# A change to a kernel

A Trainium2 kernel in raw Bass. Each change is traced through the code before it is run; then its result is given, and at the end why.

## The inputs

From the reference program:

~~~python
D_MODEL = 1024
BATCH = 1
SEQ = 512
DEPTH = 1
GRID_W = 64
CTX_LEN = 256
N_MIXERS = 4
N_MOD = 6
EPS = 1e-6
FFN_HIDDEN = -(-8 * D_MODEL // (3 * 256)) * 256
GLA_HEADS = 4
GLA_QK = D_MODEL // 2
GLA_VD = D_MODEL
GLA_DK = GLA_QK // GLA_HEADS
GLA_DV = GLA_VD // GLA_HEADS
GLA_RANK = 16
GLA_GATE_NORM = 16.0
GLA_CHUNK = 64
GLA_IN = 2 * GLA_QK + GLA_VD + D_MODEL + 2 * GLA_RANK
HY_SHORT = 3
HY_BANDS = 16
HY_EMB = 1 + 2 * HY_BANDS
HY_FILTER_DIM = 64
HY_DECAY_TARGET = 1e-2
HY_FAST_DECAY = 0.3
HY_SLOW_DECAY = 1.5
ML_HEADS = 4
ML_INNER = 2 * D_MODEL
ML_DH = ML_INNER // ML_HEADS
ML_BLOCK = 4
ML_NBLOCKS = ML_INNER // ML_BLOCK
ML_CONV = 3
ML_CHUNK = 64
S5_GROUP = 16
S5_GROUPS = D_MODEL // S5_GROUP
S5_STATE = 64
S5_DT_MIN = 1e-3
S5_DT_MAX = 1e-1
N_GLA = (DEPTH + 3) // N_MIXERS
N_HY = (DEPTH + 2) // N_MIXERS
N_ML = (DEPTH + 1) // N_MIXERS
N_S5 = DEPTH // N_MIXERS
MIX_WIDTH = D_MODEL
POOL_WIDTH = MIX_WIDTH // 2
POOL_WINDOWS = (2, 4, 8, 16)
RET_HEADS = 4
def setup_inputs(seed=0):
    out = dict(first_inputs(seed))
    for name, value in second_inputs(seed + 1).items():
        if name != "x":
            out[name + "_2"] = value
    return out
def setup_inputs(seed=0):
    import zlib
    import numpy as np
    out = dict(_drawn_inputs(seed))
    spreads = {}
    factors = {'gla_norm_g': 5.065,
     'ffn1_norm_2': 3.046,
     'pool_scale_2': 2.761,
     'ret_norm_2': 4.333,
     'ffn2_norm_2': 3.824}
    for name, (base, spread) in spreads.items():
        noise = np.random.default_rng([zlib.crc32(name.encode()), seed]).standard_normal(out[name].shape)
        drawn = base * np.exp(spread * noise) if base else spread * noise
        out[name] = jnp.asarray(drawn.astype(out[name].dtype))
    for name, factor in factors.items():
        out[name] = (out[name] * factor).astype(out[name].dtype)
    return out
~~~

## The kernel

This version passes the check below. Parts that the changes do not touch are left out, as marked.

~~~python
from contextlib import ExitStack, contextmanager
import numpy as np
import concourse.bass as bass
from concourse import mybir
ALU = mybir.AluOpType
ACT = mybir.ActivationFunctionType
F32 = mybir.dt.float32
F32R = mybir.dt.float32r
U32 = mybir.dt.uint32
P = 128
D = 1024
T = 512
TC = 256
KD = D // P
F = 2816
KF = F // P
UC = 256
CPU = UC // P
UNIT = KD * UC
EPS = 1e-6
HG = 4
# ... lines 22 to 33 left out
for _name, _w in (("c", 2 * KD), ("mod_b", 6 * KD), ("norm_g", 4 * KD), ("b_gate", 2 * HG), ("gla_g", 2),
# ... lines 35 to 39 left out
GATE_ORDER = [d * HG + h for h in range(HG) for d in range(2)]
ROOT_BANKS = (4, 5, 6, 3)
LAG = 3
class Counts:
# ... lines 44 to 55 left out
    def next(self, sem, more=1):
        self.expect(sem, more)
        return self.now(sem)
# ... lines 59 to 62 left out
    def loop(self, turns, per):
        start = dict(self.n)
        with self.eng.Fori(0, turns) as i:
            self.i, self.per = i, per
            yield i
            self.i = None
        for sem, n in self.n.items():
            grown = n - start.get(sem, 0)
            assert grown == per.get(sem, 0), (str(sem), grown, per.get(sem, 0))
            self.n[sem] = start.get(sem, 0) + turns * grown
        self.per = {}
def build(nc, a):
    with ExitStack() as ctx:
# ... lines 76 to 92 left out
        KB = 1024
        base = nc.sbuf_base
        top[0] = (base + 31) // 32 * 32
        w_raw = [place(f"w_raw{s}", [P, KD, UC]) for s in range(2)]
        w_hi = [place(f"w_hi{s}", [P, KD, UC], F32R) for s in range(2)]
        w_lo = [place(f"w_lo{s}", [P, KD, UC], F32R) for s in range(2)]
# ... lines 99 to 101 left out
        a_hi = place("a_hi", [P, KD, T], F32R, act_at)
        a_lo = place("a_lo", [P, KD, T], F32R, act_at + 16 * KB)
# ... lines 104 to 107 left out
        mod_w = [place(f"mod_w{n}", [P, KD, UC], F32, at) for n, at in
                 enumerate([act_at + 8 * KB * n for n in range(4)] + [big + n * KB for n in (8, 16, 40, 56)])]
        kT = place("kT", [P, HG, T], F32, big)
        cT = place("cT", [P, KD, TC], F32, big)
        kcT = place("kcT", [P, HG, TC], F32, big + 8 * KB)
        vc = [place(f"vc{s}", [P, 2, DV], F32, big + (12 + 2 * s) * KB) for s in range(2)]
        qT = place("qT", [P, HG, T], F32, big + 16 * KB)
# ... lines 115 to 121 left out
        G = place("G", [P, 2 * HG, T], F32, big + 40 * KB)
        ke_tok = [place(f"ke_tok{n}", [P, PAIRS, DK], F32, big + (40 + 2 * n) * KB) for n in range(8)]
        o_sq = [place(f"o_sq{n}", [P, T], F32, big + (40 + 2 * n) * KB) for n in range(8)]
        Gc = place("Gc", [P, 2 * HG, TC], F32, big + 56 * KB)
# ... lines 126 to 129 left out
        sr = place("sr", [P, KD, T], F32, big + 64 * KB)
        cst = place("cst", [P, 2 * HG, DV], F32, big + 80 * KB)
# ... lines 132 to 147 left out
        tmp = [place(f"tmp{s}", [P, T]) for s in range(4)]
# ... lines 149 to 153 left out
        sq_sum, sq_pool = dec_k[0][0], dec_k[0][2]
# ... lines 155 to 157 left out
        mod = place("mod", [P, 6 * KD, 2])
        gain = place("gain", [P, 5, KD])
        end16 = place("end16", [P, HG])
# ... lines 161 to 168 left out
        bank = [ctx.enter_context(nc.psum_tensor(f"bank{b}", [P, T], F32)) for b in range(8)]
# ... lines 170 to 178 left out
        mod_loaded, mod_used = sem("mod_tile_loaded"), sem("mod_tile_used")
# ... lines 180 to 187 left out
        scaled, norm_hi, norm_lo = sem("norm_scaled"), sem("norm_hi_done"), sem("norm_lo_done")
# ... lines 189 to 195 left out
        act_step, dve_step = sem("act_step"), sem("dve_step")
# ... lines 197 to 199 left out
        silu_r, r_copied = sem("silu_r_done"), sem("r_copied")
# ... lines 201 to 207 left out
        sums_ready, roots_ready = sem("square_sums_ready"), sem("roots_spread")
# ... lines 209 to 218 left out
        def col(name, j=0, n=1):
            return cols[:, COLS[name] + j:COLS[name] + j + n]
        def flat(t):
            return t[:].rearrange("p a b -> p (a b)")
        def spread(ap, axis, shape):
            return ap.unsqueeze(axis).to_broadcast(shape)
        def head_of(n):
            return n // 2, n % 2, (n % 2) * HG + n // 2
# ... lines 227 to 230 left out
        def _(sp):
# ... lines 232 to 236 left out
            def load(s, src, width=UNIT):
                sp.wait_ge(hi_done[s], cnt.next(hi_done[s]))
                sp.wait_ge(lo_done[s], cnt.next(lo_done[s]))
                sp.dma_start(flat(w_raw[s])[:, 0:width], src).then_inc(raw_loaded[s], 16)
            def load_tile(j):
                if j:
                    sp.wait_ge(mod_used, cnt.next(mod_used))
                sp.dma_start(flat(mod_raw), a["mod25"][j]).then_inc(mod_loaded, 16)
            for n in range(8):
                sp.dma_start(flat(mod_w[n]), a["mod01"][n]).then_inc(mod_w_loaded[n], 16)
                if n == 3:
                    sp.dma_start(small_raw[:], a["rank_w"]).then_inc(rank_loaded, 16)
            for n in range(2):
                sp.dma_start(flat(w_raw[n]), a["gla_in"][n]).then_inc(raw_loaded[n], 16)
            sp.dma_start(masks[:], a["masks"]).then_inc(masks_loaded, 16)
            sp.dma_start(reset[:], a["reset"]).then_inc(masks_loaded, 16)
            load_tile(0)
            for n in range(16):
                if n + 2 < 16:
                    m = n + 2
                    load(m % 2, a["gla_in"][m] if m < 12 else a["gla_out"][m - 12])
                load_tile(2 * n + 1)
                if n < 15:
                    load_tile(2 * n + 2)
            def ffn(w_in, w_out):
                both = {x[s]: 1 for x in (hi_done, lo_done) for s in range(2)}
                with cnt.loop(F // UC, both) as i:
                    for s in range(2):
                        load(s, w_in[bass.ds(i * 2 + s, 1)].rearrange("u p w -> p (u w)"))
                with cnt.loop(D // UC, {x: 2 for x in both}) as i:
                    for j, (k0, k1) in enumerate(OUT_PARTS):
                        src = w_out[bass.ds(i, 1), :, k0 * UC:k1 * UC].rearrange("u p w -> p (u w)")
                        load(j % 2, src, (k1 - k0) * UC)
            ffn(a["ffn0_in"], a["ffn0_out"])
            ffn(a["ffn1_in"], a["ffn1_out"])
            for n in range(10):
                load(n % 2, a["mix_in"][n])
                if n == 1:
                    sp.wait_ge(pair_out[1], 6)
                    for dst, name in ((trig, "trig"), (decay, "decay"), (pool_w, "pool_w"), (pool_n, "pool_n")):
                        sp.dma_start(dst[:], a[name]).then_inc(mix_loaded, 16)
            for n in range(4):
                load(n % 2, a["mix_out"][n])
            ffn(a["ffn2_in"], a["ffn2_out"])
            for m in range(KD):
# ... lines 282 to 285 left out
        def _(pool):
# ... lines 287 to 291 left out
            def add_squares(j, chunks):
                for c in range(CPU):
# ... lines 294 to 303 left out
                    nc.gpsimd.tensor_tensor(sq_sum[:], sq_sum[:], sq_pool[:], ALU.add).then_inc(sum_step, 1)
# ... lines 305 to 308 left out
            for m in range(KD):
                pool.wait_ge(y_scaled, KD + m + 1)
                nc.gpsimd.tensor_tensor(xT[:, m], xT[:, m], y_ffn[:, m], ALU.add).then_inc(x_added, 1)
# ... lines 312 to 316 left out
            with cnt.loop(2, {chunk_done: 2, pair_out[0]: 1, pair_out[1]: 1, sum_step: 4, pool_squared: 4}) as i:
                for j in range(2):
                    add_squares(j, [bass.ds(i * 4 + (2 * j + c), 1) for c in range(CPU)])
# ... lines 320 to 327 left out
        def _(pe):
# ... lines 329 to 342 left out
            def mod_tile(j):
                pe.wait_ge(mod_loaded, cnt.next(mod_loaded, 16))
                for k in range(KD):
                    m = mm(bank[7][:, j:j + 1], mod_raw[:, k], sc[:, k, 0:1], k == 0, k == KD - 1)
                m.then_inc(mod_used, 1)
            def unit(s, banks, acts, by_chunk=None, says=None, tile=None, roots_to=None, streamed=False):
                pe.wait_ge(lo_done[s], cnt.next(lo_done[s]))
                for b in banks:
                    take(b)
                order = [(k, c) for k in range(KD) for c in range(CPU)] if by_chunk else \
                        [(k, c) for c in range(CPU) for k in range(KD)]
                for k, c in order:
                    if by_chunk is norm_lo and c == 0:
                        pe.wait_ge(norm_lo, cnt.next(norm_lo))
                    if by_chunk is mixed_lo and c == 0 and k >= KD - HR:
                        pe.wait_ge(mixed_lo, cnt.upto(mixed_lo, k + 1))
                    m = mm3(bank[banks[c]][:], weights(s, k, c), (acts[0][:, k], acts[1][:, k]), k == 0, k == KD - 1)
                    if k == KD - 1:
                        m.then_inc(says or ready[banks[c]], 1)
                    if tile is not None and order.index((k, c)) == KD - 1:
                        mod_tile(tile)
                    if roots_to is not None and order.index((k, c)) == KD - 1:
                        broadcast(roots_to, T, tmp[3], roots_spread)
                    if streamed and c == CPU - 1:
                        pe.wait_ge(sq_streamed, cnt.next(sq_streamed))
                        m = token_sums(5, 0, tmp[k % 2], T, k == 0, k == KD - 1)
                        m.then_inc(sq_stream_used if k < KD - 1 else sums_ready, 1)
            def token_sums(b, col0, src, n, first, last):
                for j in range(n // P):
                    m = mm(bank[b][:, col0 + j:col0 + j + 1], src[:, j * P:(j + 1) * P], ones[:, 0:1], first and j == 0, last)
                return m
# ... lines 374 to 381 stand in the diff
            def stats_summed(b):
                token_sums(b, 0, sq_sum, T, True, True).then_inc(sums_ready, 1)
                broadcast(b, T, tmp[3])
            pe.wait_ge(const_set, 3)
            stats_streamed(6, T)
            stats_streamed(5, TC)
            broadcast(6, T, tmp[3])
            broadcast(5, TC, dec_k[0][2])
# ... lines 390 to 398 left out
            for b, n, parts in ((3, T, (a_hi, a_lo)), (4, TC, (hc_hi, hc_lo))):
                for k in range(KD):
                    pe.wait_ge(norm_lo, cnt.next(norm_lo))
# ... lines 402 to 404 left out
            def gla_unit(n, banks, cx):
                s = n % 2
                unit(s, banks, (a_hi, a_lo), tile=2 * n)
# ... lines 408 to 414 left out
                mod_tile(2 * n + 1)
# ... lines 416 to 444 left out
            def v_unit(h):
# ... lines 446 to 451 left out
                for b, tiles, parts in ((0, (0, 1), (a_hi, a_lo)), (1, (2, 3), (a_hi, a_lo)), (2, (0, 1), (hc_hi, hc_lo))):
                    if b == 1:
                        mod_tile(8 + 2 * h)
                    take(b)
                    for j, t in enumerate(tiles):
# ... lines 457 to 461 left out
                mod_tile(9 + 2 * h)
# ... lines 463 to 472 left out
            for h in range(HG):
                v_unit(h)
            for n in range(4):
                unit(n % 2, ((0, 1), (3, 4))[n % 2], (a_hi, a_lo), tile=16 + 2 * n)
                mod_tile(17 + 2 * n)
            filled[7] = True
            filled[3] = filled[4] = False
            def scores(n):
                qd, kd, ke = dec_k[n % 2]
                pe.wait_ge(dec_done, cnt.next(dec_done, 3))
                if n == 0:
                    pe.wait_ge(r_copied, cnt.next(r_copied))
# ... lines 485 to 491 left out
            def scan(n):
# ... lines 493 to 535 left out
                if n + 1 < 2 * HG:
                    scores(n + 1)
                pe.wait_ge(state_done, cnt.next(state_done))
                inter(NCH - 1)
            scores(0)
            for n in range(2 * HG):
                scan(n)
            pe.wait_ge(o_summed, cnt.next(o_summed, HG))
            for h in range(HG):
                m = token_sums(4, PAIRS * h, tmp[h], T, True, True)
# ... lines 546 to 560 stand in the diff
                filled[b] = False
            double_norm()
            def ffn(scaled=True, streamed=False, final=False):
                gate_free, up_free = (gate_scaled, up_scaled) if scaled else (silu_done, gated)
                def group(first=False):
                    if cnt.has(gate_free):
                        pe.wait_ge(gate_free, cnt.now(gate_free))
                    unit(0, (0, 1), (a_hi, a_lo), norm_lo if first else None, silu_in, streamed=first and streamed)
                    cnt.expect(gate_free, CPU)
                    if first and scaled and not streamed:
                        pe.wait_ge(sum_step, cnt.next(sum_step, KD))
                        token_sums(5, 0, sq_sum, T, True, True).then_inc(sums_ready, 1)
                    if cnt.has(up_free):
                        pe.wait_ge(up_free, cnt.now(up_free))
                    unit(1, (2, 3), (a_hi, a_lo), None, up_ready, roots_to=5 if first and scaled else None)
                    cnt.expect(up_free, CPU)
                    if scaled:
                        cnt.expect(gated, CPU)
                    filled[0] = filled[1] = filled[2] = filled[3] = False
                def out_body():
                    for j in range(2):
                        pe.wait_ge(pair_out[j], cnt.now(pair_out[j]))
                        for q, (k0, k1) in enumerate(OUT_PARTS):
                            s = q % 2
                            pe.wait_ge(lo_done[s], cnt.next(lo_done[s]))
                            if k1 == KF:
                                pe.wait_ge(gated, cnt.now(gated))
                            for c in range(CPU):
                                b = 4 + 2 * j + c
                                for k in range(k0, k1):
                                    m = mm3(bank[b][:], weights(s, k - k0, c), (g_hi[:, k], g_lo[:, k]), k == 0, k == KF - 1)
                                if k1 == KF:
                                    m.then_inc(out_ready, 1)
                            if k1 < KF:
                                m.then_inc(unit_used[s], 1)
                        cnt.expect(pair_out[j])
                group(True)
                with cnt.loop(F // UC - 1, {lo_done[0]: 1, lo_done[1]: 1, gated: CPU, gate_free: CPU, up_free: CPU}):
                    group()
                pe.wait_ge(gated, cnt.now(gated, CPU))
                for j in range(2):
                    cnt.expect(pair_out[j])
                if final:
                    out_body()
                    out_body()
                else:
                    with cnt.loop(2, {lo_done[0]: 4, lo_done[1]: 4, pair_out[0]: 1, pair_out[1]: 1}):
                        out_body()
            def x_summed():
                pe.wait_ge(sum_step, cnt.next(sum_step, KD))
                stats_summed(6)
            ffn(scaled=False)
            x_summed()
            ffn(streamed=True)
            for n in range(6):
# ... lines 616 to 621 left out
                unit(n % 2, banks, (a_hi, a_lo), norm_lo if n == 0 else None, proj_ready,
                     roots_to=6 if n == 1 else None)
                if n == 0:
                    pe.wait_ge(sum_step, cnt.next(sum_step, KD))
                    token_sums(6, 0, sq_sum, T, True, True).then_inc(sums_ready, 1)
                for b in banks:
                    filled[b] = False
            for n in range(2):
                pe.wait_ge(lo_done[n], cnt.next(lo_done[n]))
                pe.wait_ge(roped, cnt.upto(roped, CPU * (n + 3)))
                for b in (2 * n, 2 * n + 1):
                    for j in range(2):
                        t = 2 * (b % 2) + j
                        for k in range(KD):
                            m = mm3(bank[b][:, j * UC:(j + 1) * UC],
                                    (a_hi[:, k, t * P:(t + 1) * P], a_lo[:, k, t * P:(t + 1) * P]),
# ... lines 638 to 678 left out
            def ret_stats_of(h):
                pe.wait_ge(ret_sq, cnt.next(ret_sq))
                pe.wait_ge(mixed_lo, cnt.upto(mixed_lo, 4 + h))
                token_sums(6, 0, ret_sq_t, T, True, True).then_inc(sums_ready, 1)
                broadcast(6, T, ret_diag)
# ... lines 684 to 686 left out
            unit(0, (2, 3), (a_hi, a_lo), says=proj_ready)
# ... lines 688 to 692 left out
            unit(1, (2, 3), (a_hi, a_lo), says=proj_ready)
# ... lines 694 to 705 left out
            for n in range(4):
# ... lines 707 to 710 left out
                unit(n % 2, ((0, 1), (2, 3))[n % 2], (m_hi, m_lo), mixed_lo if n == 0 else None, mix_out)
# ... lines 712 to 715 left out
            ffn(final=True)
            x_summed()
        @block.scalar
        def _(act):
            cnt = Counts(act)
            def split_hi(s):
                act.wait_ge(raw_loaded[s], cnt.next(raw_loaded[s], 16))
                nc.scalar.activation(flat(w_hi[s]), flat(w_raw[s]), ACT.Copy).then_inc(hi_done[s], 1)
# ... lines 724 to 748 left out
            nc.scalar.activation(flat(sc), col("c", 0, 2 * KD), ACT.Silu).then_inc(silu_c_done, 1)
            act.wait_ge(rank_loaded, 16)
            nc.scalar.activation(flat(wr_hi), small_raw[:, 0], ACT.Copy).then_inc(rank_hi, 1)
            nc.scalar.activation(wg_hi[:], small_raw[:, 1], ACT.Copy).then_inc(rank_hi, 1)
            act.wait_ge(mods_done, cnt.next(mods_done))
            norm_his(a_hi, T, lambda m: mod[:, m, 0:1])
            split_hi(0)
            norm_his(hc_hi, TC, lambda m: mod[:, m, 1:2])
# ... lines 757 to 760 left out
            def gate_logs(i):
                g = GATE_ORDER[i]
                parts = [(part, tmp[2 * part + i % 2][:, 0:n]) for part, n in ((0, T), (1, TC))]
                for part, t in parts:
# ... lines 765 to 768 left out
                    nc.scalar.activation(t, bank[b][:, 0:t.shape[-1]], ACT.Abs, bias=col("b_gate", g)).then_inc(abs_done, 1)
# ... lines 770 to 784 left out
            split_hi(1)
            gate_logs(0)
            gate_logs(1)
            copy_out(0, qT[:, 0])
            copy_out(1, qT[:, 1])
            split_hi(0)
            gate_logs(2)
            gate_logs(3)
# ... lines 793 to 809 stand in the diff
                for b in range(2):
                    act.wait_ge(ready[b], cnt.next(ready[b]))
                    nc.scalar.activation(v[:, 2 * b:2 * b + 2, h * DV:(h + 1) * DV],
                                         bank[b][:].rearrange("p (t e) -> p t e", t=2), ACT.Copy).then_inc(free[b], 1)
                act.wait_ge(ready[2], cnt.next(ready[2]))
                split_hi(h % 2)
            def decays(n):
# ... lines 817 to 823 left out
                nc.scalar.activation(qd[:], gate, ACT.Exp, scale=1.0 / GATE_NORM).then_inc(exp_done, 1)
                nc.scalar.activation(kd[:], gate, ACT.Exp, scale=-1.0 / GATE_NORM).then_inc(exp_done, 1)
                nc.scalar.activation(ends[n % 2][:], gate.rearrange("p (c t) -> p c t", t=CHUNK)[:, :, ends_at(d)], ACT.Exp,
                                     scale=1.0 / GATE_NORM).then_inc(exp_done, 1)
            decays(0)
            for n in range(4):
                b = ((0, 1), (3, 4))[n % 2]
# ... lines 831 to 838 stand in the diff
            def o_squares(h):
                for e in range(2):
                    b = 2 * (h % 2) + e
# ... lines 842 to 847 stand in the diff
                if n >= 2 and n % 2 == 0:
                    o_squares(n // 2 - 1)
                if n + 1 < 2 * HG:
                    decays(n + 1)
            o_squares(HG - 1)
            for m in range(KD):
                act.wait_ge(scaled, cnt.next(scaled))
                nc.scalar.activation(a_hi[:, m], sr[:, m], ACT.Copy).then_inc(norm_hi, 1)
# ... lines 856 to 867 left out
            def x_upper(gains):
                for m in range(KD):
                    done = pair_out[m // 2 % 2] if m % 2 else chunk_done
                    act.wait_ge(done, cnt.next(done))
                    nc.scalar.activation(a_hi[:, m], xT[:, m], ACT.Copy, scale=gains(m)).then_inc(norm_hi, 1)
# ... lines 873 to 875 left out
            def ffn(scaled=True, final=False):
                def group(first=False):
                    split_hi(1)
                    if first and scaled:
                        copy_roots(5)
                    if not scaled and cnt.has(gated):
                        act.wait_ge(gated, cnt.now(gated))
                    for c in range(CPU):
                        if scaled:
                            act.wait_ge(gate_scaled, cnt.next(gate_scaled))
                            nc.scalar.activation(tmp[c][:], tmp[c][:], ACT.Silu).then_inc(silu_done, 1)
                        else:
                            act.wait_ge(silu_in, cnt.next(silu_in))
                            nc.scalar.activation(tmp[c][:], bank[c][:], ACT.Silu).then_inc(silu_done, 1)
                    split_hi(0)
                    act.wait_ge(up_ready, cnt.next(up_ready, CPU))
                    if not scaled:
                        cnt.expect(gated, CPU)
                def out_body(final=False):
                    for j in range(2):
                        split_hi(1)
                        act.wait_ge(unit_used[0], cnt.next(unit_used[0]))
                        split_hi(0)
                        act.wait_ge(unit_used[1], cnt.next(unit_used[1]))
                        split_hi(1)
                        if not (final and j == 1):
                            act.wait_ge(unit_used[0], cnt.next(unit_used[0]))
                            split_hi(0)
                            act.wait_ge(out_ready, cnt.next(out_ready, CPU))
                group(True)
                with cnt.loop(F // UC - 1, {raw_loaded[0]: 16, raw_loaded[1]: 16, up_ready: CPU,
                                            **({gate_scaled: CPU} if scaled else {silu_in: CPU, gated: CPU})}):
                    group()
                if final:
                    out_body()
                    out_body(True)
                else:
                    with cnt.loop(2, {raw_loaded[0]: 64, raw_loaded[1]: 64, unit_used[0]: 4, unit_used[1]: 2,
                                      out_ready: 2 * CPU}):
                        out_body()
            stream_squares(xT, T, True)
            norm_his(a_hi, T, lambda m: mod[:, 3 * KD + m, 0:1])
            ffn(scaled=False)
            for m in range(KD):
                act.wait_ge(x_added, cnt.next(x_added))
                nc.scalar.activation(a_hi[:, m], xT[:, m], ACT.Copy, scale=col("ffn1_g", m)).then_inc(norm_hi, 1)
# ... lines 922 to 925 left out
            ffn()
# ... lines 927 to 929 left out
            x_upper(lambda m: col("mix_g", m))
# ... lines 931 to 939 left out
            for n in range(2):
                for b in (2 * n, 2 * n + 1):
                    act.wait_ge(ready[b], cnt.next(ready[b]))
                    for j in range(2):
                        t = 2 * (b % 2) + j
                        nc.scalar.activation(vr[:, t, n * UC:(n + 1) * UC], bank[b][:, j * UC:(j + 1) * UC], ACT.Copy,
                                             scale=root4[:, t:t + 1]).then_inc(v_copied, 1)
                split_hi(n)
            for g in range(4):
                act.wait_ge(pool_mapped, cnt.next(pool_mapped))
                nc.scalar.activation(m_hi[:, g], bank[6][:], ACT.Copy, scale=col("pool_scale", g)).then_inc(mixed_hi, 1)
# ... lines 951 to 953 left out
            def gate_unit(n):
                for c in range(CPU):
                    act.wait_ge(gate_out, cnt.next(gate_out))
                    g = gr[:, CPU * n + c]
                    nc.scalar.activation(g, g, ACT.Silu).then_inc(gate_silu, 1)
# ... lines 959 to 980 left out
            x_upper(lambda m: col("ffn2_g", m))
            for j in range(2):
                cnt.expect(pair_out[j])
            ffn(final=True)
        @block.vector
        def _(dve):
            cnt = Counts(dve)
            V = nc.vector
            def split_lo(s):
                dve.wait_ge(hi_done[s], cnt.next(hi_done[s]))
                V.tensor_tensor(flat(w_lo[s]), flat(w_raw[s]), flat(w_hi[s]).bitcast(F32), ALU.subtract).then_inc(lo_done[s], 1)
            def mean_square(b, n, width):
                dve.wait_ge(sums_ready, cnt.next(sums_ready))
                V.tensor_scalar(col4[:, 0:n], bank[b][:, 0:n], 1.0 / width, EPS, ALU.mult, ALU.add).then_inc(var_done, 1)
# ... lines 995 to 1002 left out
            def norm_parts(src, b, gains, n, hi, lo, shift=None):
                def lower(m):
# ... lines 1005 to 1007 left out
                    if shift is None:
                        V.tensor_tensor(lo[:, m], t, up, ALU.subtract).then_inc(norm_lo, 1)
                        cnt.expect(norm_lo)
                    else:
                        V.scalar_tensor_tensor(lo[:, m], t, shift(m), up, ALU.add, ALU.subtract).then_inc(norm_lo, 1)
                        cnt.expect(norm_lo)
                for m in range(KD):
                    if m >= 2:
                        dve.wait_ge(norm_lo, cnt.now(norm_lo))
# ... lines 1017 to 1033 left out
            V.tensor_tensor(flat(wr_lo), small_raw[:, 0], flat(wr_hi).bitcast(F32), ALU.subtract).then_inc(rank_lo, 1)
# ... lines 1035 to 1039 left out
            V.tensor_tensor(mod[:, 0:2 * KD], bank[7][:, 0:4 * KD].rearrange("p (j v) -> p j v", v=2),
                            spread(col("mod_b", 0, 2 * KD), 2, [P, 2 * KD, 2]), ALU.add).then_inc(dve_step, 1)
            dve.wait_ge(dve_step, cnt.next(dve_step))
            for u in range(2):
                V.scalar_tensor_tensor(gain[:, u], mod[:, KD:2 * KD, u], 1.0, col("norm_g", 0, KD), ALU.add, ALU.mult).then_inc(mods_done, 1)
                cnt.expect(mods_done)
            dve.wait_ge(mods_done, cnt.now(mods_done))
            norm_parts(xT, 6, lambda m: gain[:, 0, m:m + 1], T, a_hi, a_lo, lambda m: mod[:, m, 0:1])
            dve.wait_ge(norm_lo, cnt.now(norm_lo))
            split_lo(0)
            norm_parts(cT, 5, lambda m: gain[:, 1, m:m + 1], TC, hc_hi, hc_lo, lambda m: mod[:, m, 1:2])
# ... lines 1051 to 1064 left out
            def log_gates(i):
                g = GATE_ORDER[i]
                parts = ((G, 0, T), (Gc, 1, TC))
                for dst, part, n in parts:
                    dve.wait_ge(abs_done, cnt.next(abs_done))
                    V.tensor_scalar(dst[:, g], bank[3 + 2 * part + i % 2][:, 0:n], col("b_gate", g), 0.0, ALU.add, ALU.min).then_inc(log_min, 1)
# ... lines 1071 to 1076 left out
                for dst, part, n in parts:
                    dve.wait_ge(log_gate, cnt.now(log_gate, 1 - part))
                    x = dst[:, g, ::-1] if part == 0 and g >= HG else dst[:, g]
                    keep = reset[:] if part == 0 else one[:, 0:1].to_broadcast([P, n])
                    V.tensor_tensor_scan(x, keep, x, 0.0, ALU.mult, ALU.add).then_inc(scanned, 1)
                    cnt.expect(scanned)
                if g < HG:
                    dve.wait_ge(scanned, cnt.now(scanned))
                    V.tensor_scalar(end16[:, g:g + 1], Gc[:, g, TC - 1:TC], 1.0 / GATE_NORM, None, ALU.mult).then_inc(ctx_end, 1)
            log_gates(0)
            log_gates(1)
            split_lo(0)
# ... lines 1089 to 1100 stand in the diff
                dve.wait_ge(ready[2], cnt.next(ready[2]))
                V.tensor_copy(flat(vc[h % 2]), bank[2][:]).then_inc(free[2], 1)
                split_lo(h % 2)
                dve.wait_ge(ctx_state_ready, cnt.next(ctx_state_ready))
                V.tensor_copy(cst[:, 2 * h:2 * h + 2].rearrange("p a b -> p (a b)"), bank[6][:]).then_inc(free[6], 1)
            def rest(n):
                h, d, g = head_of(n)
# ... lines 1108 to 1111 left out
            def decayed(n, j):
                h = n // 2
                qd, kd, ke = dec_k[n % 2]
                dve.wait_ge(exp_done, cnt.next(exp_done))
                if j == 0:
                    V.tensor_tensor(ke[:], ke[:], kT[:, h], ALU.mult).then_inc(dec_done, 1)
                elif j == 1:
                    V.scalar_tensor_tensor(qd[:], qd[:], DK ** -0.5, qT[:, h], ALU.mult, ALU.mult).then_inc(dec_done, 1)
                else:
# ... lines 1121 to 1126 stand in the diff
                    V.scalar_tensor_tensor(sr[:, m], bank[2 * (h % 2) + e][:], col("gla_g", e), sr[:, m],
                                           ALU.mult, ALU.mult).then_inc(free[2 * (h % 2) + e], 1)
                V.tensor_tensor(tmp[h][:], o_sq[h][:], o_sq[HG + h][:], ALU.add).then_inc(o_summed, 1)
            for d in range(2):
                V.memset(flat(st[d]), 0.0).then_inc(dve_step, 1)
                dve.wait_ge(dve_step, cnt.next(dve_step))
            rest(0)
            rest(1)
            for j in range(3):
                decayed(0, j)
            for n in range(4):
                split_lo(n % 2)
            dve.wait_ge(mod_used, cnt.next(mod_used, 3 * KD))
            V.tensor_tensor(mod[:, 2 * KD:5 * KD, 0], bank[7][:, 0:3 * KD], col("mod_b", 2 * KD, 3 * KD), ALU.add).then_inc(free[7], 1)
            cnt.expect(free[7])
            dve.wait_ge(free[7], cnt.now(free[7]))
# ... lines 1143 to 1149 stand in the diff
                dve.wait_ge(scan_scores, cnt.next(scan_scores))
                V.copy_predicated(st[d][:], spread(masks[:, d].bitcast(U32), 1, [P, PAIRS, P]),
                                  bank[4][:].rearrange("p (t q) -> p t q", q=P)).then_inc(st_done, 1)
                for j in range(NCH - 1):
                    w = 7 * n + j
                    dve.wait_ge(kv_ready, cnt.next(kv_ready))
                    if j:
# ... lines 1157 to 1162 left out
                    V.scalar_tensor_tensor(state[w % 4][:], prev, ends[n % 2][:, c:c + 1], bank[6 + j % 2][:, 0:DV],
                                           ALU.mult, ALU.add).then_inc(state_done, 1)
# ... lines 1165 to 1167 left out
                    elif 2 <= j < 5 and n + 1 < 2 * HG:
                        decayed(n + 1, j - 2)
                    elif j == 5 and n + 2 < 2 * HG:
                        rest(n + 2)
            for n in range(2 * HG):
                scan(n)
            gate_o(HG - 1)
            mean_square(4, HG * PAIRS, DV)
            dve.wait_ge(root_done, cnt.next(root_done))
            for h in range(HG):
                diagonal(tmp[h], PAIRS, PAIRS * h)
            def lower_o(m):
                dve.wait_ge(norm_hi, cnt.next(norm_hi))
                V.tensor_tensor(a_lo[:, m], sr[:, m], a_hi[:, m].bitcast(F32), ALU.subtract).then_inc(norm_lo, 1)
                cnt.expect(norm_lo)
            for m in range(KD):
                if m % 2 == 0:
                    dve.wait_ge(roots_ready, cnt.next(roots_ready))
                V.tensor_tensor(sr[:, m], sr[:, m], bank[ROOT_BANKS[m // 2]][:], ALU.mult).then_inc(scaled, 1)
# ... lines 1187 to 1190 left out
            V.memset(sq_sum[:], 0.0).then_inc(dve_step, 1)
            dve.wait_ge(dve_step, cnt.next(dve_step))
            for n in range(4):
                for c in range(CPU):
                    dve.wait_ge(y_squared, cnt.next(y_squared))
                    if cnt.has(sum_step):
                        dve.wait_ge(sum_step, cnt.now(sum_step))
                    V.tensor_tensor(sq_sum[:], sq_sum[:], tmp[c][:], ALU.add).then_inc(sum_step, 1)
# ... lines 1199 to 1209 stand in the diff
                    if m < KD:
                        V.scalar_tensor_tensor(y[:, m], y[:, m], gain[:, c, m:m + 1], bank[6][:], ALU.mult, ALU.mult).then_inc(y_scaled, 1)
                        cnt.expect(y_scaled)
                    if m:
                        dve.wait_ge(y_scaled, cnt.now(y_scaled, 1 if m < KD else 0))
                        V.tensor_tensor(xT[:, m - 1], xT[:, m - 1], y[:, m - 1], ALU.add).then_inc(x_added, 1)
                stats(5, tmp[3])
                norm_parts(xT, 5, gains, T, a_hi, a_lo, shift)
            def x_lower(m, gains):
                dve.wait_ge(norm_hi, cnt.next(norm_hi))
                V.scalar_tensor_tensor(a_lo[:, m], xT[:, m], gains(m), a_hi[:, m].bitcast(F32),
                                       ALU.mult, ALU.subtract).then_inc(norm_lo, 1)
                cnt.expect(norm_lo)
# ... lines 1223 to 1227 left out
            def sum_pair(banks, chunks, half, to_x, j, squares):
# ... lines 1229 to 1232 left out
                for c in range(CPU):
# ... lines 1234 to 1241 left out
                    else:
                        V.scalar_tensor_tensor(at[c], b, 0.5 if half else 1.0, at[c], ALU.mult, ALU.add).then_inc(out, 1)
# ... lines 1244 to 1253 left out
                for c in range(CPU):
                    dve.wait_ge(sq_done, cnt.now(sq_done, 1 - c))
                    dve.wait_ge(sum_step, cnt.now(sum_step))
                    V.tensor_tensor(sq_sum[:], sq_sum[:], tmp[c][:], ALU.add).then_inc(sum_step, 1)
                    cnt.expect(sum_step)
            def ffn(to_x, scaled=True, last_ffn=False):
# ... lines 1260 to 1299 left out
                def out_body(i, final=False):
                    for j in range(2):
# ... lines 1302 to 1306 left out
                        chunks = [bass.ds(i * 4 + (2 * j + c), 1) if not isinstance(i, int) else 4 * i + 2 * j + c for c in range(CPU)]
                        sum_pair((4 + 2 * j, 5 + 2 * j), chunks, True, to_x, j, last_ffn or not to_x)
                def hidden(t, m0, c):
                    if isinstance(m0, int):
                        return t[:, m0 + c]
                    return t[:, bass.ds(m0 * CPU + (CPU + c), 1)].rearrange("p o t -> p (o t)")
                group(0, True)
                for j in range(2):
                    V.memset(sq_sum[:, j * (T // 2):(j + 1) * (T // 2)], 0.0).then_inc(pair_out[j], 1)
                    cnt.expect(pair_out[j])
                with cnt.loop(F // UC - 1, {hi_done[0]: 1, hi_done[1]: 1, up_ready: CPU, silu_done: CPU,
# ... lines 1318 to 1320 left out
                dve.wait_ge(gated, cnt.now(gated))
                if last_ffn:
                    out_body(0)
                    out_body(1, True)
                else:
                    with cnt.loop(2, {hi_done[0]: 4, hi_done[1]: 4, out_ready: 2 * CPU, chunk_done: 2,
                                      sum_step: 2 * CPU, pair_out[0]: 1, pair_out[1]: 1,
# ... lines 1328 to 1333 stand in the diff
                if m < KD:
                    V.scalar_tensor_tensor(y_ffn[:, m], y_ffn[:, m], gain[:, 4, m:m + 1], bank[6][:],
                                           ALU.mult, ALU.mult).then_inc(y_scaled, 1)
                if m >= LAG:
                    x_lower(m - LAG, lambda m: col("ffn1_g", m))
            ffn(True)
            for m in range(KD):
                x_lower(m, lambda m: col("mix_g", m))
# ... lines 1342 to 1348 left out
            def pooling(g):
# ... lines 1350 to 1353 left out
                while s < w:
                    nxt = tmp[2 + turn]
                    V.tensor_copy(nxt[:, 0:s], cur[:, 0:s])
                    V.tensor_tensor(nxt[:, s:T], cur[:, s:T], cur[:, 0:T - s], ALU.add).then_inc(dve_step, 1)
                    dve.wait_ge(dve_step, cnt.next(dve_step))
                    cur, s, turn = nxt, 2 * s, 1 - turn
                V.tensor_tensor(cur[:, 0:16], cur[:, 0:16], pool_n[:, g], ALU.mult).then_inc(dve_step, 1)
                dve.wait_ge(dve_step, cnt.next(dve_step))
# ... lines 1362 to 1364 left out
            def rotate(n):
                dst = kr if n < 4 else qr
                for c in range(CPU):
# ... lines 1368 to 1375 left out
                    V.tensor_tensor(dst[:, h], b[:], trig[:, 0], ALU.mult).then_inc(dve_step, 1)
                    dve.wait_ge(dve_step, cnt.next(dve_step))
                    V.tensor_tensor(dst[:, h], dst[:, h], t[:], ALU.add).then_inc(roped, 1)
# ... lines 1379 to 1387 left out
            V.tensor_tensor(trig[:], trig[:], spread(roots[:], 1, [P, 2, T]), ALU.mult).then_inc(dve_step, 1)
            dve.wait_ge(dve_step, cnt.next(dve_step))
# ... lines 1390 to 1408 left out
            def ret_state(h):
# ... lines 1410 to 1414 left out
                for t in (1, 2):
                    dve.wait_ge(r_state, cnt.now(r_state))
                    V.scalar_tensor_tensor(r[:, t], r[:, t - 1], whole, bank[7][:, t * P:(t + 1) * P], ALU.mult, ALU.add).then_inc(r_state, 1)
                    cnt.expect(r_state)
            def ret_gated(h):
# ... lines 1420 to 1423 left out
                V.scalar_tensor_tensor(gr[:, h], bank[h % 2][:], col("ret_g", h), gr[:, h], ALU.mult, ALU.mult).then_inc(ret_o, 1)
# ... lines 1425 to 1435 left out
            for g in range(4):
                dve.wait_ge(mixed_hi, cnt.next(mixed_hi))
                V.scalar_tensor_tensor(m_lo[:, g], bank[6][:], col("pool_scale", g), m_hi[:, g].bitcast(F32),
# ... lines 1439 to 1467 left out
            V.memset(sq_sum[:], 0.0).then_inc(dve_step, 1)
            dve.wait_ge(dve_step, cnt.next(dve_step))
# ... lines 1470 to 1473 left out
            for m in range(KD):
                x_lower(m, lambda m: col("ffn2_g", m))
            ffn(True, last_ffn=True)
            stats(6, tmp[3])
            for m in range(KD):
                V.scalar_tensor_tensor(y_ffn[:, m], xT[:, m], col("final_g", m), bank[6][:], ALU.mult, ALU.mult).then_inc(out_done, 1)
def _units(w):
    n = w.shape[1] // UC
    return w.reshape(KD, P, n, UC).transpose(2, 1, 0, 3).reshape(n, P, UNIT)
# ... lines 1483 to 1485 left out
def _out_units(w):
    return w.reshape(KF, P, D // UC, UC).transpose(2, 1, 0, 3).reshape(D // UC, P, KF * UC)
# ... lines 1488 to 1515 left out
def kernel(x, c, ctx, c_ctx, mod_w, mod_b, norm_g, ffn_w_in, ffn_w_out, gla_w_in, gla_w_gate, gla_b_gate,
# ... lines 1517 to 1523 left out
    gate = np.zeros((2 * RANK, 2, HG * DK), f)
# ... lines 1525 to 1528 left out
    mod = np.asarray(mod_w)[0]
# ... lines 1530 to 1536 left out
    arrays = {
        "cols": np.concatenate([c2, _cols(np.asarray(mod_b)[0]), _cols(np.asarray(norm_g)[0]),
# ... lines 1539 to 1543 left out
        "mod01": _units(mod[:, :2 * D]), "mod25": _tiles(mod[:, 2 * D:]),
        "gla_in": np.concatenate([_units(k), _units(q), _units(v), _units(r)]),
        "rank_w": np.stack([rank, gate], 1),
        "gla_out": _units(np.asarray(gla_w_out)[0]),
        "ffn0_in": pairs(ffn_in[:, :F], ffn_in[:, F:]), "ffn0_out": _out_units(np.asarray(ffn_w_out)[0]),
# ... lines 1549 to 1567 left out
~~~

## The check

Each version is built for the chip and then run in the instruction-level simulator with its race detector on. The run must end, and the outputs must be finite and agree with the reference within bounds. A version can fail by a data race, a semaphore race, a deadlock, NaN or inf, wrong values, a read of memory that it has not written, or a refusal by the build. The simulator fills memory that was never written with NaN and refuses most reads of bytes that still belong to an earlier tile. The race detector takes semaphore waits and drains, with what follows from them, as order. Queue order serves between TensorE's matmuls and transposes, except in the row-tile case below; on another engine it does not order a compute instruction's write after an earlier compute instruction's read, whatever the distance. It also counts as data races, when nothing orders them, two engines on one PSUM bank and 32-partition quadrant, reads included; two matmuls from different row tiles of one tiling mode into one bank and quadrant; and two Pool instructions in which different Q7 cores both read or both write the same 16 partitions, the cores being counted from each operand's start partition. A wait on an engine's compute instruction covers its earlier compute instructions. Most reads of SBUF or PSUM bytes last written under another tensor's name are refused, padding included.

## Change 1, to the kernel above

~~~diff
--- before.py
+++ after.py
@@ -374,8 +374,10 @@
             def broadcast(b, n, diag, says=roots_ready):
                 pe.wait_ge(diag_done, cnt.next(diag_done))
                 mm(bank[b][:, 0:n], ones[:], diag[:, 0:n], True, True).then_inc(says, 1)
-            def stats_streamed(b, n):
+            def stats_streamed(b, n, tiles=()):
                 for m in range(KD):
+                    if m in (3, 6) and tiles:
+                        mod_tile(tiles[m // 3 - 1])
                     pe.wait_ge(sq_streamed, cnt.next(sq_streamed))
                     ins = token_sums(b, 0, tmp[m % 2], n, m == 0, m == KD - 1)
                     ins.then_inc(sq_stream_used if m < KD - 1 else sums_ready, 1)
@@ -546,15 +548,21 @@
             m.then_inc(sums_ready, 1)
             take(3)
             filled[3] = False
+            mod_tile(24)
             for h in range(HG):
                 broadcast(ROOT_BANKS[h], T, tmp[h])
             for n in range(4):
-                unit(n % 2, ((0, 1), (2, 3))[n % 2], (a_hi, a_lo), norm_lo if n == 0 else None, tile=24 + 2 * n)
-                mod_tile(25 + 2 * n)
+                unit(n % 2, ((0, 1), (2, 3))[n % 2], (a_hi, a_lo), norm_lo if n == 0 else None)
             def double_norm():
-                stats_summed(6)
-                stats_streamed(5, T)
+                token_sums(6, 0, sq_sum, T, True, True).then_inc(sums_ready, 1)
+                mod_tile(26)
+                broadcast(6, T, tmp[3])
+                mod_tile(27)
+                stats_streamed(5, T, (28, 29))
+                mod_tile(30)
                 broadcast(5, T, tmp[3])
+                mod_tile(31)
+            mod_tile(25)
             pe.wait_ge(sum_step, cnt.next(sum_step, KD))
             for b in range(4):
                 take(b)
@@ -793,17 +801,21 @@
             copy_out(0, qT[:, 2])
             copy_out(1, qT[:, 3])
             split_hi(1)
-            for h in range(HG):
+            def context_decays(h):
                 act.wait_ge(ctx_end, cnt.upto(ctx_end, h + 1))
                 act.wait_ge(scanned, cnt.upto(scanned, 2 * (2 * h + 2)))
                 nc.scalar.activation(dec_k[0][0][:, 0:TC], Gc[:, h], ACT.Exp, scale=-1.0 / GATE_NORM,
                                      bias=end16[:, h:h + 1]).then_inc(ctx_exp, 1)
                 nc.scalar.activation(dec_k[0][0][:, TC + 1:2 * TC], Gc[:, HG + h, 0:TC - 1], ACT.Exp,
                                      scale=1.0 / GATE_NORM).then_inc(ctx_exp, 1)
+            context_decays(0)
+            for h in range(HG):
                 act.wait_ge(ctx_keys_ready, cnt.next(ctx_keys_ready))
                 if h:
                     act.wait_ge(ctx_state_ready, cnt.upto(ctx_state_ready, h))
                 nc.scalar.activation(dec_k[0][1][:], bank[5][:], ACT.Copy).then_inc(ctx_tok, 1)
+                if h + 1 < HG:
+                    context_decays(h + 1)
                 if h < 2:
                     gate_logs(4 + 2 * h)
                     gate_logs(5 + 2 * h)
@@ -831,8 +843,6 @@
                 for c in range(CPU):
                     copy_out(b[c], sr[:, CPU * n + c], r_copied if (n, c) == (3, 1) else None)
                 split_hi(n % 2)
-            act.wait_ge(r_copied, cnt.next(r_copied))
-            nc.scalar.activation(flat(sr), flat(sr), ACT.Silu).then_inc(silu_r, 1)
             def turned_keys(n):
                 act.wait_ge(scan_keys, cnt.next(scan_keys))
                 nc.scalar.activation(flat(ke_tok[head_of(n)[2]]), bank[5][:], ACT.Copy).then_inc(ke_done, 1)
@@ -842,6 +852,8 @@
                     act.wait_ge(o_ready, cnt.next(o_ready))
                     nc.scalar.activation(o_sq[h + HG * e][:], bank[b][:], ACT.Square).then_inc(o_squared, 1)
             turned_keys(0)
+            act.wait_ge(r_copied, cnt.next(r_copied))
+            nc.scalar.activation(flat(sr), flat(sr), ACT.Silu).then_inc(silu_r, 1)
             decays(1)
             for n in range(1, 2 * HG):
                 turned_keys(n)
@@ -1089,12 +1101,16 @@
             log_gates(2)
             log_gates(3)
             split_lo(1)
-            for h in range(HG):
+            def context_key(h):
                 dve.wait_ge(ctx_exp, cnt.next(ctx_exp, 2))
                 V.memset(dec_k[0][0][:, TC:TC + 1], 1.0).then_inc(dve_step, 1)
                 dve.wait_ge(dve_step, cnt.next(dve_step))
                 e = dec_k[0][0][:].rearrange("p (d t) -> p d t", d=2)
                 V.tensor_tensor(e, e, spread(kcT[:, h], 1, [P, 2, TC]), ALU.mult).then_inc(ctx_key, 1)
+            context_key(0)
+            for h in range(HG):
+                if h + 1 < HG:
+                    context_key(h + 1)
                 if h < 2:
                     log_gates(4 + 2 * h)
                     log_gates(5 + 2 * h)
@@ -1121,6 +1137,7 @@
                     V.tensor_tensor(kd[:], kd[:], kT[:, h], ALU.mult).then_inc(dec_done, 1)
                     dve.wait_ge(exp_done, cnt.next(exp_done))
             def gate_o(h):
+                dve.wait_ge(silu_r, 1)
                 for e in range(2):
                     dve.wait_ge(o_squared, cnt.next(o_squared))
                     m = 2 * h + e
@@ -1143,7 +1160,6 @@
             V.tensor_tensor(gain[:, 2], mod[:, 2 * KD:3 * KD, 0], col("norm_g", KD, KD), ALU.mult)
             V.scalar_tensor_tensor(gain[:, 3], mod[:, 4 * KD:5 * KD, 0], 1.0, col("norm_g", 2 * KD, KD), ALU.add, ALU.mult).then_inc(dve_step, 1)
             dve.wait_ge(dve_step, cnt.next(dve_step))
-            dve.wait_ge(silu_r, cnt.next(silu_r))
             def scan(n):
                 h, d, g = head_of(n)
                 order = range(NCH) if d == 0 else range(NCH)[::-1]
@@ -1199,11 +1215,6 @@
                     cnt.expect(sum_step)
                 if n < 3:
                     split_lo(n % 2)
-            dve.wait_ge(mod_used, cnt.next(mod_used, KD))
-            V.tensor_tensor(mod[:, 5 * KD:, 0], bank[7][:, 3 * KD:4 * KD], col("mod_b", 5 * KD, KD), ALU.add).then_inc(dve_step, 1)
-            dve.wait_ge(dve_step, cnt.next(dve_step))
-            V.tensor_tensor(gain[:, 4], mod[:, 5 * KD:, 0], col("norm_g", 3 * KD, KD), ALU.mult).then_inc(dve_step, 1)
-            dve.wait_ge(dve_step, cnt.next(dve_step))
             def double_norm(y, c, gains, shift=None):
                 stats(6, tmp[3])
                 for m in range(KD + 1):
@@ -1328,6 +1339,11 @@
                                       **({} if to_x else {sq_done: 2 * CPU})}) as i:
                         out_body(i)
             double_norm(y_gla, 2, lambda m: gain[:, 3, m:m + 1], lambda m: mod[:, 3 * KD + m, 0:1])
+            dve.wait_ge(mod_used, cnt.next(mod_used, KD))
+            V.tensor_tensor(mod[:, 5 * KD:, 0], bank[7][:, 3 * KD:4 * KD], col("mod_b", 5 * KD, KD), ALU.add).then_inc(dve_step, 1)
+            dve.wait_ge(dve_step, cnt.next(dve_step))
+            V.tensor_tensor(gain[:, 4], mod[:, 5 * KD:, 0], col("norm_g", 3 * KD, KD), ALU.mult).then_inc(dve_step, 1)
+            dve.wait_ge(dve_step, cnt.next(dve_step))
             ffn(False, scaled=False)
             stats(6, tmp[3])
             for m in range(KD + LAG):
~~~

### Trace

1. Hunks in order.
- PE `stats_streamed` gains `tiles`, calling `mod_tile` at m = 3 and 6 (bank 7, `mod_loaded`, `mod_used`, `mod_raw`).
- PE: `mod_tile(24)` now precedes the four root broadcasts. The four gla_out units lose `tile=24 + 2 * n` and `mod_tile(25 + 2 * n)`. `mod_tile(25)` comes after those units; 26 to 31 go inside `double_norm`.
- ACT: `context_decays(h)` is split out and runs one head ahead (`dec_k[0][0]`, `ctx_exp`).
- ACT: the Silu on `sr` moves behind `turned_keys(0)` (`r_copied`, `silu_r`).
- DVE: `context_key(h)` runs one head ahead.
- DVE: `gate_o` waits `silu_r` at 1; the wait ahead of the scan goes.
- DVE: the reads of bank 7 columns 24 to 31, `mod[:, 5 * KD:]` and `gain[:, 4]` move behind `double_norm(...)`.
- SP has no hunk.

2. Bank 7 under tile 24. `mod_tile` takes no bank. The previous users are the state products: DVE reads `bank[6 + j % 2]` for j up to NCH − 2, followed by `.then_inc(state_done, 1)`. PE executes `pe.wait_ge(state_done, cnt.next(state_done))` before `inter(NCH - 1)` in each scan, and also waits `o_summed`, which DVE raises later still. So DVE has finished with bank 7 before tile 24 writes it. The `first_mm` of each column clears the written-bits of the whole bank, as the Trainium skill's PSUM page states, but the data of finished columns remains, and each tile's eight matmuls run to their end before the next tile starts. Columns 24 to 31 survive.

3. Bank 7 on the reading side. DVE waits `mod_used` for eight more, 24 + 8 = 32, so all tiles are complete. The next PE writer of bank 7 is `out_body` with j = 1 (b = 4 + 2 + 1), behind `pe.wait_ge(pair_out[j], ...)`. Its first increment is the DVE `sq_sum` memset inside `ffn`, issued after the bank 7 read, and a wait on an engine's compute instruction covers its earlier compute instructions. No conflict. `gain[:, 4]` is first read in the `y_ffn` loop after `ffn(False, scaled=False)`, so the later write is still early enough.

4. The context pipeline on ACT. `context_decays(1)` overwrites `dec_k[0][0]` in trip h = 0. Has PE finished reading head 0's keys? ACT has just passed `act.wait_ge(ctx_keys_ready, ...)` and copied bank 5, which PE filled from those keys; the PE lines themselves are left out. The scan requirements are `scanned` 2 * (2h + 2): for head 1 that is 8, and gates 0 to 3 give 2 each, 8, before the loop. For head 2 it is 12, and gates 4 and 5 are done in trip 0 on both engines, ahead of trip 1's `context_decays(2)`. For head 3 it is 16, reached by gates 6 and 7 in trip 1. No cycle shows between ACT and DVE: `context_key(h + 1)` precedes `log_gates(4 + 2 * h)`, and needs only gates up to 2h + 3.

5. The Silu on `sr`. It waits `r_copied`, the same increment that PE's `scores(0)` waits, so `turned_keys(0)` in front of it depends on nothing later. `gate_o` is the printed reader of `sr`, now behind `dve.wait_ge(silu_r, 1)`; `silu_r` is incremented once. That closes.

6. The loading order of the mod tiles. There is one `mod_raw` buffer: `load_tile(j)` runs `sp.wait_ge(mod_used, cnt.next(mod_used))` for j > 0, so load j waits `mod_used` ≥ j, meaning tiles 0 to j − 1 have been used. SP is one stream, and a wait stops everything behind it. Its trips:
- n = 0: weights m = 2, tiles 1 and 2.
- n = 11: m = 13 (gla_out[1]), tiles 23 and 24.
- n = 12: m = 14 (gla_out[2]), tile 25 (needs 25 uses, tiles 0 to 24), tile 26 (needs 26 uses, tiles 0 to 25).
- n = 13: m = 15 (gla_out[3]), tiles 27 and 28.

So the weights of gla_out[3] are not issued until tile 25 has been used.

7. Does PE use tile 25 before it needs gla_out[3]? Formerly yes: unit n = 0 consumed 24, and `mod_tile(25 + 2 * n)` consumed 25 right after it. Now the PE order is `mod_tile(24)`, broadcasts, `unit` for n = 0, 1, 2, 3, then `mod_tile(25)`. The call's indentation puts it outside `def double_norm`, at the level of the `for`, and after the loop. Nothing between uses a mod tile.

8. Unit by unit. n = 0 uses m = 12 and n = 1 uses m = 13, both loaded by SP trip 11. n = 2 uses m = 14, loaded in trip 12 ahead of tile 25. Tile 25's load passes, `mod_used` being 25 after `mod_tile(24)`. Tile 26's load waits `mod_used` ≥ 26. On PE, n = 3 begins with `pe.wait_ge(lo_done[s], cnt.next(lo_done[s]))`, s = 1, for m = 15.

9. Who can raise that `lo_done[1]`? `split_lo(1)` on DVE waits `hi_done[1]`; `split_hi(1)` on ACT waits `raw_loaded[1]`; that comes only from SP's `load(1, a["gla_out"][3])` in trip 13. SP is at `load_tile(26)` waiting for the 26th `mod_used`, whose only source is `mod_tile(25)` on PE behind unit 3. PE waits DVE, DVE waits ACT, ACT waits SP, SP waits PE. No other instruction increments `mod_used`, `mod_raw` has no second slot, and the SP lines of this loop are printed in full. The cycle is closed on every schedule.

10. Remaining place: inside `double_norm` the tiles 26 to 31 come in order, and no further gla weight load interleaves with them beyond tile 26 in a way that PE needs first. It is never reached.

11. Weighing. The context pipeline, the Silu move and bank 7 show no unordered access in the printed lines; PE's context key lines are left out. The certain fault is the circular wait among SP, PE, DVE and ACT at the fourth output unit. The forecast is that the run stops there, with SP held on `mod_used` 26 and PE on `lo_done[1]`.

Verdict before the run: it deadlocks (chance of passing: 3 in 100).

### Result

The version deadlocked.

~~~text
DeadlockException: Deadlock detected!
simulate(): machine quiescent with 19 timeline(s) still parked — deadlock:
  core 0 I-268: parked on SemWait { wait: SyncWait { sync_type: semaphore, id: 135, ant_name: Some("mod_tile_used"), wait_mode: sem_ge_imm, wait_value: Some(26), wait_reg: None }, receive_overhead_ns: 0 }
  core 0 I-2979: parked on SemWait { wait: SyncWait { sync_type: semaphore, id: 121, ant_name: Some("weight_lo_done1"), wait_mode: sem_ge_imm, wait_value: Some(8), wait_reg: None }, receive_overhead_ns: 12 }
  core 0 I-560: parked on SemWait { wait: SyncWait { sync_type: semaphore, id: 148, ant_name: Some("mean_square_done"), wait_mode: sem_ge_imm, wait_value: Some(4), wait_reg: None }, receive_overhead_ns: 35 }
  core 0 I-6379: parked on SemWait { wait: SyncWait { sync_type: semaphore, id: 117, ant_name: Some("raw_loaded1"), wait_mode: sem_ge_imm, wait_value: Some(128), wait_reg: None }, receive_overhead_ns: 8 }
[cut]
~~~

## Trying a fix

Step 9 found this: SP is parked on `mod_tile_used` 26, PE on `weight_lo_done1` 8; cut message. Hoisting only `mod_tile(25)` leaves DVE's n = 2 `split_lo(0)` needing `ffn0_in[0]`, behind `load_tile(31)`, before `double_norm`. SP must issue both weights before tile 25.

~~~diff
--- before.py
+++ after.py
@@ -253,20 +253,26 @@
             load_tile(0)
             for n in range(16):
-                if n + 2 < 16:
+                if n < 12:
                     m = n + 2
                     load(m % 2, a["gla_in"][m] if m < 12 else a["gla_out"][m - 12])
+                elif n == 12:
+                    load(0, a["gla_out"][2])
+                    load(1, a["gla_out"][3])
+                    load(0, a["ffn0_in"][0])
                 load_tile(2 * n + 1)
                 if n < 15:
                     load_tile(2 * n + 2)
-            def ffn(w_in, w_out):
+            def ffn(w_in, w_out, ahead=0):
                 both = {x[s]: 1 for x in (hi_done, lo_done) for s in range(2)}
-                with cnt.loop(F // UC, both) as i:
+                if ahead:
+                    load(1, w_in[1])
+                with cnt.loop(F // UC - ahead, both) as i:
                     for s in range(2):
-                        load(s, w_in[bass.ds(i * 2 + s, 1)].rearrange("u p w -> p (u w)"))
+                        load(s, w_in[bass.ds(i * 2 + (2 * ahead + s), 1)].rearrange("u p w -> p (u w)"))
                 with cnt.loop(D // UC, {x: 2 for x in both}) as i:
                     for j, (k0, k1) in enumerate(OUT_PARTS):
                         src = w_out[bass.ds(i, 1), :, k0 * UC:k1 * UC].rearrange("u p w -> p (u w)")
                         load(j % 2, src, (k1 - k0) * UC)
-            ffn(a["ffn0_in"], a["ffn0_out"])
+            ffn(a["ffn0_in"], a["ffn0_out"], 1)
             ffn(a["ffn1_in"], a["ffn1_out"])
             for n in range(10):
~~~

`gla_out[3]` and `ffn0_in[0]` now wait only for earlier splits, so the output units and DVE's n = 2 split can finish before tiles 26 to 31 are used. The slot order and weight counts stay: one pair is peeled, ten remain in the loop. The next weight, `ffn0_in[1]`, is first split after `double_norm`. The main risk is left-out lines, such as ACT's output splits or a buffer sharing bytes with `mod_raw`, now live longer. A pass is likely. Chance of passing: 83 in 100.

The patched version passed the check.

The run confirms that the circular wait is gone; it was not run on a chip. This cures the fault and keeps every moved PE tile. It gives up one overlap: `load_tile(25)` now waits until `gla_out[2]` is split. "SP must issue both weights before tile 25" is false: `gla_out[3]` need only precede `load_tile(26)`, `ffn0_in[0]` `load_tile(27)`. Hoisting `mod_tile(25)` alone was not run, so the second cycle is derived.

## Why change 1 failed

The deciding rule comes from the code: a wait holds back everything behind it on one stream, and the one `mod_raw` buffer forces load j to wait for j uses. Before the change `mod_tile(25 + 2 * n)` stood directly after unit 0, so SP moved on; `mod_tile(30)` was used in unit 3, so the first `ffn0_in` load did not depend on `double_norm` either. A chip would hang as well: the Trainium skill's page on debugging hangs names an unsatisfiable set of semaphore waits as a cause.

The trace in hindsight. The forecast was right, by the right cause; steps 6 to 9 decided it. Step 5 is inexact in calling `gate_o` the printed reader of `sr`: the DVE loop that raises `scaled`, `lower_o` and the ACT copy into `a_hi` read it too, all after `gate_o`, so that conclusion stands. Step 4 leaned on PE context lines that are left out, as it said.

Step 10 looked only for gla weights behind tile 26 and passed over the first `ffn0_in` load, which DVE's split in the n = 2 trip needs before `double_norm`. The failing run stopped before the bank 7 read of step 3; the patched version ran it and passed. The wait on `mean_square_done` at 4 is not explained by the trace.

To carry over. When a consumer of a stream with a fixed number of buffers is moved later on one engine, replay the loading queue in its own order, past the end of the loop: a load behind the stalled one may be what that engine, or one it waits for, needs before it reaches the moved consumer.
